# A change to a kernel

A Trainium2 kernel in raw Bass. Each change is traced through the code before it is run; then its result is given, and at the end why.

## The inputs

From the reference program:

~~~python
D_MODEL = 2048
BATCH = 1
SEQ = 512
DEPTH = 1
CHUNK = 64
D_RWKV = D_MODEL // 2
D_HGRN = D_MODEL - D_RWKV
RWKV_HEAD = 64
RWKV_HEADS = D_RWKV // RWKV_HEAD
DECAY_RANK = max(32, int(round(1.8 * D_RWKV ** 0.5 / 32)) * 32)
A_RANK = max(32, int(round(1.8 * D_RWKV ** 0.5 / 32)) * 32)
VRES_RANK = max(32, int(round(1.3 * D_RWKV ** 0.5 / 32)) * 32)
HGRN_EXPAND = 128
HGRN_HEADS = D_HGRN // HGRN_EXPAND
HGRN_HEAD_V = D_HGRN // HGRN_HEADS
RWKV_COLS = 4 * D_RWKV + DECAY_RANK + A_RANK
HGRN_COLS = 4 * D_HGRN
IN_COLS = RWKV_COLS + HGRN_COLS
ALPHA = (2 * DEPTH) ** 0.25
BETA = (8 * DEPTH) ** -0.25
LN_EPS = 1e-5
GN_EPS = 64e-5
RMS_EPS = 1e-5
LB_FLOOR = 1e-30
DEPTH_2 = 2
Q_BLOCK = 128
N_MIXERS = 2
EPS = 1e-6
A_HEADS = 16
A_NOPE = 128
A_ROPE = 64
A_QK = A_NOPE + A_ROPE
A_V = 128
A_Q_LORA = 512
A_KV_LORA = 512
A_WIDTH = A_HEADS * A_V
A_IN = A_Q_LORA + A_KV_LORA + A_ROPE + A_WIDTH
ROPE_THETA = 10000.0
B_HEADS = 8
B_HD = 128
B_V = 2 * B_HD
def setup_inputs(seed=0):
    out = dict(first_inputs(seed))
    for name, value in second_inputs(seed + 1).items():
        if name != "x":
            out[name + "_2"] = value
    return out
def setup_inputs(seed=0):
    import zlib
    import numpy as np
    out = dict(_drawn_inputs(seed))
    spreads = {}
    factors = {'w_decay_up': 8.0,
     'a0': 5.928,
     'k_k': 8.0,
     'k_a': 5.586,
     'ln_x_w': 5.898,
     'ln_x_b': 8.0,
     'g_norm_w': 4.612,
     'a_norm_2': 8.0,
     'a_q_norm_2': 8.0,
     'a_kv_norm_2': 8.0,
     'a_q_gain_2': 8.0,
     'a_k_gain_2': 8.0,
     'b_norm_2': 3.537,
     'b_q_gain_2': 6.818,
     'b_k_gain_2': 6.805,
     'b_lambda_q2_2': 11.087,
     'b_subln_2': 62.168,
     'b_lambda_k1_2': 4.473}
    for name, (base, spread) in spreads.items():
        noise = np.random.default_rng([zlib.crc32(name.encode()), seed]).standard_normal(out[name].shape)
        drawn = base * np.exp(spread * noise) if base else spread * noise
        out[name] = __import__('jax').numpy.asarray(drawn.astype(out[name].dtype))
    for name, factor in factors.items():
        out[name] = (out[name] * factor).astype(out[name].dtype)
    return out
~~~

## The kernel

This version passes the check below. Parts that the changes do not touch are left out, as marked.

~~~python
from contextlib import ExitStack
import numpy as np
import concourse.bass as bass
from concourse import mybir
ACT = mybir.ActivationFunctionType
ALU = mybir.AluOpType
AX = mybir.AxisListType
F32 = mybir.dt.float32
F32R = mybir.dt.float32r
I32 = mybir.dt.int32
P = 128
SEQ = 512
D_MODEL = 2048
KB = D_MODEL // P
TB = SEQ // P
# ... lines 16 to 18 left out
PAIRS = D_RWKV // P
# ... lines 20 to 65 left out
H_LEVELS = (64, 32, 16, 8, 4, 2, 1)
# ... lines 67 to 104 left out
CH_EYE, CH_LEVEL = 0, 2 * P
CH_RESET = CH_LEVEL + P * len(H_LEVELS)
CH_END = CH_RESET + SEQ
class Steps:
    def __init__(self, sem, names):
        self.sem, self.order, self.at = sem, names.split(), 0
        self.n = len(self.order)
        assert len(set(self.order)) == self.n
    def done(self, name, turn=0):
        return turn * self.n + (self.order.index(name) + 2)
# ... lines 115 to 122 left out
    def after(self, turns=1):
        return turns * self.n + 1
T_LORA = 0
T_RWKV = T_LORA + 1
T_HGRN = T_RWKV + 4 * PAIRS
T_OUT1 = T_HGRN + 4 * H_HEADS
# ... lines 129 to 145 left out
def tokens(ap, width):
    return ap.rearrange("p (c t) -> p c t", t=width)
def spread(ap, n, width):
    return ap.unsqueeze(2).to_broadcast([ap.shape[0], n, width])
def repeat(ap, n):
    return ap.unsqueeze(1).to_broadcast([ap.shape[0], n, ap.shape[1]])
# ... lines 152 to 154 left out
def build(nc, io):
    stack = ExitStack()
    with stack:
        sem = lambda name: stack.enter_context(nc.semaphore(name))
        steps_of = {"pe": [], "act": [], "dve": []}
        def steps(name, names):
            steps_of[name.split("_")[-1]].append(sem(name))
            return Steps(steps_of[name.split("_")[-1]][-1], names)
# ... lines 163 to 165 left out
        proj = [stack.enter_context(nc.psum_tensor(f"proj{b}", [P, 512], F32)) for b in range(4)]
# ... lines 167 to 206 left out
        tile_free = sem("tile_free")
# ... lines 208 to 234 left out
        def split_weights(pool):
            def split(s, unit, turn, pieces=PIECES):
# ... lines 237 to 242 left out
                for q in range(pieces):
                    pool.wait_ge(hi_done, PIECES * unit + q + 1)
                    pool.tensor_tensor(part(lo_v, s, q), part(raw_v, s, q), part(hi_v, s, q).bitcast(F32),
                                       ALU.subtract).then_inc(w_split, 1)
# ... lines 247 to 346 left out
        def start_act(act):
# ... lines 348 to 355 left out
            act.activation(half1[:, 0:N1], par1[:, 0:N1], ACT.Copy, scale=0.5).then_inc(S1_ACT.mark("half1"), 1)
            act.wait_ge(S1_DVE.sem, S1_DVE.done("lb_d"))
            act.activation(lbt[:, 16:24], lbt[:, 8:16], ACT.Exp).then_inc(S1_ACT.mark("e_lb"), 1)
            act.wait_ge(S1_DVE.sem, S1_DVE.done("lb_rest"))
            act.activation(lbt[:, 56:64], lbt[:, 40:48], ACT.Ln, scale=2.0 ** 60).then_inc(S1_ACT.mark("l_floor"), 1)
            act.activation(lbs[:, 8:16], lbt[:, 48:56], ACT.Ln).then_inc(S1_ACT.mark("l_rest"), 1)
            stage_end(act, 1, [(S1_ACT.sem, S1_ACT.after())])
        def start_dve(dve):
            for n in range(KB):
                dve.wait_ge(S1_ACT.sem, S1_ACT.done(f"hi{n}"))
                dve.tensor_tensor(x_blocks(1, n), tokens(work[n % 4][:, :], P), x_blocks(0, n).bitcast(F32),
                                  ALU.subtract).then_inc(S1_DVE.mark(f"lo{n}"), 1)
# ... lines 368 to 372 left out
            dve.tensor_tensor(lbt[:, 8:16], logits, lbt[:, 0:8], ALU.subtract).then_inc(S1_DVE.mark("lb_d"), 1)
# ... lines 374 to 378 left out
            dve.tensor_tensor(lbt[:, 0:8], lbt[:, 32:40], lbt[:, 32:40], ALU.subtract).then_inc(S1_DVE.mark("lb"), 1)
# ... lines 380 to 387 left out
            dve.tensor_tensor(lbs[:, 16:24], lbs[:, 8:16], lbs[:, 0:8], ALU.subtract).then_inc(S1_DVE.mark("l_diff"), 1)
            stage_end(dve, 1, [(S1_DVE.sem, S1_DVE.after())])
        RSQRT = "half_bits guess rx rh rw rv ry sx sh out_"
        def rsqrt_steps(dve, steps, turn, scratch, y, w, out, tag=""):
            n = out.shape[1]
            x, h = (scratch[:, k * n:(k + 1) * n] for k in range(2))
            done = lambda ins, name: ins.then_inc(steps.mark(tag + name), 1)
# ... lines 395 to 433 left out
        PR_DVE = steps("prep_dve", "d_k s_k kx d_r s_r a lw kt km L rk Lx ss " + RSQRT + " rsx K kkn kka B ends A R d_v s_v")
# ... lines 435 to 437 left out
        RW_DVE = steps("rw_dve", "bv mB0 mB1 mK0 mK1 tt1 tt2 T1 d_z s_z " +
                       lv("Y{0} X{0} T{0}").replace("Y2", "Y2 zz").replace(f" T{LEVELS[-1]}", "") + " " +
# ... lines 440 to 465 left out
        ends = small[:, 48:56]
# ... lines 467 to 469 left out
        HEADS = (slice(0, 64), slice(64, 128))
# ... lines 471 to 627 left out
        def rwkv_prep_act(act, p):
# ... lines 629 to 631 left out
            act.activation(a_gate, work[1][:, :], ACT.Tanh, bias=h1("a0", p), scale=0.5).then_inc(PR_ACT.mark("ta"), 1)
            act.activation(log_w, work[2][:, :], ACT.Tanh, bias=h1("w0", p), scale=0.5).then_inc(PR_ACT.mark("tw"), 1)
# ... lines 634 to 638 left out
            act.activation(e_inc, log_l, ACT.Exp).then_inc(PR_ACT.mark("einc"), 1)
            act.activation(e_neg, log_l, ACT.Exp, scale=-1.0).then_inc(PR_ACT.mark("eneg"), 1)
            yield
            need(PR_DVE, "Lx")
            act.activation(e_exc, e_exc, ACT.Exp).then_inc(PR_ACT.mark("eexc"), 1)
        def turn_heads(act, dst, bank):
            for q in range(2):
                for h in range(2):
                    ins = act.activation(dst.rearrange("p (b q d) -> p b q d", q=2, d=64)[HEADS[h], :, q],
                                         work[bank][:, :].rearrange("p (b h d) -> p b h d", h=2, d=64)[HEADS[q], :, h],
                                         ACT.Copy)
            return ins
        def rwkv_within_act(act, p):
# ... lines 652 to 656 left out
            act.activation(gate, sh[:, Z_], ACT.Tanh, scale=0.5).then_inc(RW_ACT.mark("tz"), 1)
        def rwkv_chunks_act(act, p, prep):
            need = lambda steps, name: act.wait_ge(steps.sem, steps.done(name, p))
            need(RW_DVE, f"X{LEVELS[-1]}")
            for c in range(1, NC_R - 1):
# ... lines 662 to 665 left out
                act.activation(st_d[:, :], st[:, old], ACT.Copy, scale=ends[:, c:c + 1])\
# ... lines 667 to 676 left out
        def rwkv_dve(dve):
            for j in range(4):
                ins = dve.memset(y[:, j * Y0:j * Y0 + 1], 0.0)
            ins.then_inc(LORA_DVE.mark("zero_y"), 1)
            dve.wait_ge(tile_free, T_LORA + 1)
            dve.wait_ge(LORA_DVE.sem, LORA_DVE.done("zero_y"))
            dve.tensor_tensor(diff, y_prev(0), yt(0), ALU.subtract).then_inc(LORA_DVE.mark("d"), 1)
# ... lines 684 to 694 left out
        def shift(dve, p, j, steps, name):
            dve.wait_ge(tile_free, T_RWKV + 4 * p + j + 1)
            dve.wait_ge(steps.sem, steps.so_far(p))
            dve.tensor_tensor(diff, y_prev(j), yt(j), ALU.subtract).then_inc(steps.mark("d_" + name), 1)
# ... lines 699 to 702 left out
        def rwkv_prep_dve(dve, p):
            need = lambda steps, name: dve.wait_ge(steps.sem, steps.done(name, p))
            chain = lambda: dve.wait_ge(PR_DVE.sem, PR_DVE.so_far(p))
            done = lambda ins, name: ins.then_inc(PR_DVE.mark(name), 1)
# ... lines 707 to 721 left out
            done(dve.tensor_scalar(k_mod, a_gate, 1.0, p1("k_a", p), ALU.subtract, ALU.mult), "kt")
# ... lines 723 to 733 left out
            done(dve.tensor_tensor(e_exc, log_l, log_w, ALU.subtract), "Lx")
# ... lines 735 to 758 left out
            done(dve.tensor_copy(ends, tokens(e_inc, 64)[:, :, 63]), "ends")
            done(dve.scalar_tensor_tensor(ar[:, :, 0, :], tokens(kk, 64), -1.0, tokens(e_exc, 64),
                                          ALU.mult, ALU.mult), "A")
            done(dve.tensor_tensor(ar[:, :, 1, :], tokens(sh[:, R_], 64), tokens(e_inc, 64), ALU.mult), "R")
            yield
            yield from shift(dve, p, V_, PR_DVE, "v")
        def rwkv_within_dve(dve, p):
            need = lambda steps, name: dve.wait_ge(steps.sem, steps.done(name, p))
            chain = lambda: dve.wait_ge(RW_DVE.sem, RW_DVE.so_far(p))
            done = lambda ins, name: ins.then_inc(RW_DVE.mark(name), 1)
# ... lines 769 to 772 left out
            for name, dst, banks in (("B", nb, (3, 1)), ("K", nk, (0, 2))):
                for half in range(2):
                    need(RW_PE, f"A{name}{half}")
                    done(dve.tensor_tensor(dst[:, 4 * half:4 * half + 4],
                                           work[banks[half]][:, :].rearrange("p (c x t) -> p c x t", c=4, x=2),
                                           mask_ar.unsqueeze(1).to_broadcast([P, 4, 2, 64]), ALU.mult),
# ... lines 779 to 788 left out
            for n, m in enumerate(LEVELS):
# ... lines 790 to 805 left out
        def rwkv_chunks_dve(dve, p, prep):
            need = lambda steps, name: dve.wait_ge(steps.sem, steps.done(name, p))
            chain = lambda: dve.wait_ge(RW_DVE.sem, RW_DVE.so_far(p))
            done = lambda ins, name: ins.then_inc(RW_DVE.mark(name), 1)
            need(RW_ACT, "Ks")
            for c in range(NC_R):
# ... lines 812 to 822 left out
                need(RW_PE, f"S{c}")
                new = slice(((c + 1) % 2) * 64, ((c + 1) % 2) * 64 + 64)
                if c == 0:
                    done(dve.tensor_scalar(st[:, new], work[0][:, 128:192], ends[:, 0:1], None, ALU.mult), f"S{c}")
                else:
                    need(RW_ACT, f"Sd{c}")
                    need(RW_PE, f"O{c - 1}")
                    done(dve.scalar_tensor_tensor(st[:, new], work[0][:, 128:192], ends[:, c:c + 1], st_d[:, :],
                                                  ALU.mult, ALU.add), f"S{c}")
                run(prep, PREP_DVE_OPS[c][2])
            run(prep, 1)
            need(RW_PE, f"O{NC_R - 1}")
            chain()
            done(dve.tensor_reduce(small[:, 24:32], tokens(work[3][:, :], 64), AX.X, ALU.add), "gmean")
            chain()
            done(dve.scalar_tensor_tensor(tokens(g_cen, 64), spread(small[:, 24:32], NC_R, 64), -1.0 / 64,
                                          tokens(work[3][:, :], 64), ALU.mult, ALU.add), "gcen")
            need(RW_ACT, "gsq")
            done(dve.tensor_reduce(small[:, 24:32], tokens(g_sq, 64), AX.X, ALU.add), "gvar")
            chain()
            done(dve.tensor_scalar(work[3][:, 0:8], small[:, 24:32], 1.0 / 64, GN_EPS, ALU.mult, ALU.add), "gvar2")
            rsqrt(dve, RW_DVE, p, work[3][:, 0:16], small[:, 24:32], small[:, 40:48], small[:, 32:40], "g_")
            chain()
            done(dve.tensor_tensor(tokens(g_cen, 64), tokens(g_cen, 64), spread(small[:, 32:40], NC_R, 64), ALU.mult),
                 "on")
            run(prep)
            need(RW_ACT, "back")
            done(dve.scalar_tensor_tensor(g_out, g_out, h1("gn_w", p), bonus, ALU.mult, ALU.add), "o1")
            chain()
            done(dve.scalar_tensor_tensor(mix_v[:, bass.ds(p, 1), :].rearrange("p a t -> p (a t)"), g_out, h1("gn_b", p),
                                          gate, ALU.add, ALU.mult), "out")
        class OutStage:
            def __init__(self, tag, number, unit, tile, source, o_hi, o_lo):
                self.number, self.unit, self.tile = number, unit, tile
                self.source, self.o_hi, self.o_lo = source, o_hi, o_lo
                self.hi = steps(f"{tag}_hi_act", " ".join(f"hi{k}" for k in range(KB)))
                self.lo = steps(f"{tag}_lo_dve", " ".join(f"lo{k}" for k in range(KB)))
                self.sum = sem(f"{tag}_sum")
        def out_half(pe, st_, i, j, h):
            unit, tile = st_.unit + 8 * i + 4 * h + j, st_.tile + 4 * i + j
            pe.wait_ge(w_split, PIECES * (unit + 1))
            if h == 0:
                pe.wait_ge(tile_free, tile - 3)
            s = (st_.unit + j) % SLOTS
            for k in range(UNIT_KB):
                b = h * UNIT_KB + k
                pe.wait_ge(st_.lo.sem, st_.lo.done(f"lo{b}"))
                mm = multiply(pe, proj[j % 4][:, :], hi_v[:, s, k], lo_v[:, s, k],
                              st_.o_hi[b], st_.o_lo[b], b == 0, b == KB - 1)
                if k == UNIT_KB - 1:
                    mm.then_inc(w_used, 1)
                yield
        def out_first_halves(pe, st_):
            for j in range(4):
                yield from out_half(pe, st_, 0, j, 0)
        def out_last_unit(st_, i, j):
            return st_.unit + 8 * i + 4 + j
        def out_weights(sp, st_, w):
            with sp.Fori(0, KB // 4) as i:
                for h in range(2):
                    for j in range(4):
                        slot = (st_.unit + j) % SLOTS
                        load_unit(sp, st_.unit + 8 * i + 4 * h + j, slot,
                                  [(raw_v[:, slot, 4 * q:4 * q + 4],
                                    w[k:k + 512, bass.ds((4 * i + j) * P, P)].rearrange("(k p) c -> p k c", p=P))
                                   for q, k in ((0, 1024 * h), (1, 1024 * h + 512))])
        def out_split_act(act, st_, blocks):
            for k in blocks:
                act.activation(st_.o_hi[k], st_.source[:, k], ACT.Copy).then_inc(st_.hi.mark(f"hi{k}"), 1)
        def out_split_dve(dve, st_, blocks):
            for k in blocks:
                dve.wait_ge(st_.hi.sem, st_.hi.done(f"hi{k}"))
                dve.tensor_tensor(st_.o_lo[k], st_.source[:, k], st_.o_hi[k].bitcast(F32),
                                  ALU.subtract).then_inc(st_.lo.mark(f"lo{k}"), 1)
        FIRST, LAST = range(UNIT_KB), range(UNIT_KB, KB)
        def flat(ap):
            return ap.rearrange("p a t -> p (a t)")
        o_hi4 = tokens(nc.alloc_sbuf_tensor_at("o_hi4", [P, KB * SEQ], F32R, offset=stage_start)[:, :], SEQ)
        o_lo4 = tokens(nc.alloc_sbuf_tensor_at("o_lo4", [P, KB * SEQ], F32R, offset=o_start)[:, :], SEQ)
        OUT1 = OutStage("out1", 4, U_OUT1, T_OUT1, mix_v, *([v[:, b] for b in range(KB)] for v in (o_hi4, o_lo4)))
# ... lines 903 to 910 stand in the diff
            hg_steps.append(f"Q{m} K{m}")
            hg_steps.append("att" if n == 0 else "m{0} a{0}".format(H_LEVELS[n - 1]))
        hg_steps.append("m1 a1 S1 S2 S3 ms " + RSQRT + " o1 out")
        HG_DVE = steps("hg_dve", " ".join(hg_steps))
        hgrn_consts = sem("hgrn_consts")
        a3 = Arena(nc, stage_start + 4 * UNIT_KB * SEQ, nc.sbuf_usable_end)
        c_hgrn = a3.take("c_hgrn", CH_END)
        hy = a3.take("hy", 4 * SEQ)
        hyt = tokens(hy[:, :], SEQ)
        sig = a3.take("sig", 2 * SEQ)
        ht = [a3.take(f"hg_tmp{n}", SEQ) for n in range(10)]
        de = [a3.take(f"decay{n}", SEQ) for n in range(2)]
        qe = [a3.take(f"q_level{n}", SEQ // 2) for n in range(2)]
        ke = [a3.take(f"k_level{n}", SEQ // 2) for n in range(2)]
        masked = a3.take("masked", SEQ // 2)
        att = a3.take("att", SEQ)
        i_t = a3.take("i_tok", SEQ)
        kd_t = a3.take("kd_tok", SEQ)
        hst = a3.take("h_state", 2 * P)
        h_small = a3.take("h_small", 3 * 4)
        HQ, HZ, HF, HI = range(4)
        def in_pairs(v):
            return v.rearrange("p (g q t) -> p g q t", q=2, t=P)
        def straight_and_back(v):
            v = in_pairs(v)
            return v[:, :, 0], v[:, :, 1, ::-1]
        def blocks(v, m, h):
            return v.rearrange("p g (x h m) -> p g x h m", h=2, m=m)[:, :, :, h]
        HGRN_COL = (0, 3 * D_HGRN, D_HGRN, 2 * D_HGRN)
        def hgrn_project(pe, h):
            for j in range(4):
                yield from project(pe, U_HGRN + 8 * h + 2 * j, T_HGRN + 4 * h + j, j, U_HGRN + 2 * j)
        def hgrn_pe(pe):
            part = hgrn_project(pe, 1)
            for parts in hgrn_mix_pe(pe, 0, 14):
                run(part, 2 * parts)
            run(part)
            with pe.Fori(2, H_HEADS) as i:
                part = hgrn_project(pe, i)
                for parts in hgrn_mix_pe(pe, i - 1):
                    run(part, 2 * parts)
                run(part)
            part = out_first_halves(pe, OUT1)
            for parts in hgrn_mix_pe(pe, H_HEADS - 1):
                run(part, 2 * parts)
            run(part)
            stage_end(pe, 3, [(HG_PE.sem, HG_PE.after(H_HEADS))])
        def hgrn_mix_pe(pe, h, before=12):
            need = lambda steps, name: pe.wait_ge(steps.sem, steps.done(name, h))
            yield 2
            pe.wait_ge(HG_DVE.sem, HG_DVE.after(h))
            pe.wait_ge(tile_free, T_HGRN + 4 * h + HI + 1)
            for name, src, bank in (("it", hyt[:, HI], 1), ("kd", ht[9][:, :], 2)):
                if name == "kd":
                    yield before - 2
                    need(HG_DVE, "kd")
                for c in range(TB):
                    mm = pe.transpose(work[bank][:, c * P:(c + 1) * P], src[:, c * P:(c + 1) * P], ident)
                mm.then_inc(HG_PE.mark(name), 1)
            for c in range(TB):
                cs = slice(c * P, (c + 1) * P)
                mm = pe.matmul(work[3][:, cs], ht[2][:, cs], sig[:, cs], start=True, stop=True)
            mm.then_inc(HG_PE.mark("diag"), 1)
            for n, m in enumerate(H_LEVELS):
                yield 2
                need(HG_DVE, f"K{m}")
                if n == 0:
                    need(HG_ACT, "kd")
                if n == 1:
                    need(HG_DVE, "att")
                if n >= 2:
                    need(HG_DVE, f"m{H_LEVELS[n - 2]}")
                for g in range(TB // 2):
                    gs = slice(g * P, (g + 1) * P)
                    mm = pe.matmul(work[2 + n % 2][:, gs], ke[n % 2][:, gs], qe[n % 2][:, gs], start=True, stop=True)
                mm.then_inc(HG_PE.mark(f"L{m}"), 1)
            for c in range(TB - 1):
                cs = slice(c * P, (c + 1) * P)
                mm = pe.matmul(work[1][:, cs], kd_t[:, cs], i_t[:, cs], start=True, stop=True)
            mm.then_inc(HG_PE.mark("KV"), 1)
            yield 2
            need(HG_DVE, "a1")
            for c in range(TB):
                cs = slice(c * P, (c + 1) * P)
                if c:
                    need(HG_DVE, f"S{c}")
                    pe.matmul(work[0][:, cs], hst[:, (c % 2) * P:(c % 2) * P + P], ht[5][:, cs],
                              start=True, stop=False)
                pe.matmul(work[0][:, cs], i_t[:, cs], att[:, cs], start=(c == 0), stop=True)\
                  .then_inc(HG_PE.mark(f"O{c}"), 1)
            yield 1
            need(HG_ACT, "osq")
            for b in range(TB):
                mm = pe.matmul(work[2][:, b:b + 1], ht[8][:, b * P:(b + 1) * P], ones[:, 0:1], start=True, stop=True)
            mm.then_inc(HG_PE.mark("ss"), 1)
            yield 2
            need(HG_DVE, "out_")
            for b in range(TB):
                mm = pe.transpose(work[3][:, b * P:(b + 1) * P], h_small[:, 4 + b:5 + b].to_broadcast([P, P]), ident)
            mm.then_inc(HG_PE.mark("inv"), 1)
        def hgrn_act(act):
            act.preload_act_table_set("natural_log_exp_and_others")
            act.dma_start(c_hgrn[:, :], io["c_hgrn"]).then_inc(hgrn_consts, 16)
            def take_tiles(h):
                for j in range(4):
                    tile_done(act, U_HGRN + 8 * h + 2 * j + 1)
                    if j == HI:
                        for q, out in enumerate(straight_and_back(hyt[:, j])):
                            ins = act.activation(out, in_pairs(proj[j][:, :])[:, :, q], ACT.Copy)
                    else:
                        ins = act.activation(hyt[:, j], proj[j][:, :], ACT.Copy)
                    ins.then_inc(tile_free, 1)
            take_tiles(0)
            with act.Fori(1, H_HEADS) as i:
                hgrn_mix_act(act, i - 1)
                take_tiles(i)
            hgrn_mix_act(act, H_HEADS - 1)
            OUT1.hi.marked_in_loop(UNIT_KB)
            stage_end(act, 3, [(HG_ACT.sem, HG_ACT.after(H_HEADS))])
        def hgrn_mix_act(act, h):
            need = lambda steps, name: act.wait_ge(steps.sem, steps.done(name, h))
            chain = lambda: act.wait_ge(HG_ACT.sem, HG_ACT.so_far(h))
            step = lambda name, out, in_, func, **kw: act.activation(out, in_, func, **kw)\
# ... lines 1034 to 1062 stand in the diff
            step("ekd", t[7], t[7], ACT.Exp)
            for n, m in enumerate(H_LEVELS):
                need(HG_DVE, f"D{m}")
                d_even, d_odd = halves(de[n % 2][:, :], m)
                e_even, e_odd = halves(work[n % 2][:, :], m)
                act.activation(e_odd, d_odd, ACT.Exp)
                step(f"E{m}", e_even, d_even, ACT.Exp, scale=-1.0)
                if n == 0:
                    need(HG_PE, "kd")
                    step("kd", kd_t[:, :], work[2][:, :], ACT.Copy)
            need(HG_PE, "O3")
            step("o", t[7], work[0][:, :], ACT.Copy)
            chain()
            step("osq", t[8], t[7], ACT.Square)
        def hgrn_dve(dve):
            dve.wait_ge(hgrn_consts, 16)
            with dve.Fori(0, H_HEADS) as h:
                hgrn_mix_dve(dve, h)
            OUT1.lo.marked_in_loop(UNIT_KB)
            stage_end(dve, 3, [(HG_DVE.sem, HG_DVE.after(H_HEADS))])
        def hgrn_mix_dve(dve, h):
            need = lambda steps, name: dve.wait_ge(steps.sem, steps.done(name, h))
            chain = lambda: dve.wait_ge(HG_DVE.sem, HG_DVE.so_far(h))
# ... lines 1086 to 1120 stand in the diff
                chain()
                done(dve.tensor_tensor(tokens(de[n % 2][:, :], 2 * m), b,
                                       b[:, :, m - 1:m].to_broadcast([P, SEQ // (2 * m), 2 * m]), ALU.subtract), f"D{m}")
            def add_level(n):
                m = H_LEVELS[n]
                need(HG_PE, f"L{m}")
                chain()
                done(dve.tensor_tensor(tokens(masked[:, :], P), tokens(work[2 + n % 2][:, 0:SEQ // 2], P),
                                       repeat(c_hgrn[:, CH_LEVEL + P * n:CH_LEVEL + P * (n + 1)], TB // 2), ALU.mult),
                     f"m{m}")
                _, odd = halves(att[:, :], m)
                chain()
                done(dve.tensor_tensor(odd, odd, masked[:, :].rearrange("p (x m) -> p x m", m=m), ALU.add), f"a{m}")
            differences(0)
            for n, m in enumerate(H_LEVELS):
                if n + 1 < len(H_LEVELS):
                    differences(n + 1)
                need(HG_ACT, f"E{m}")
                if n >= 2:
                    need(HG_PE, f"L{H_LEVELS[n - 2]}")
                e_odd = halves(work[n % 2][:, :], m)[1]
                q_odd = halves(sig[:, 0:SEQ], m)[1]
                done(dve.tensor_tensor(qe[n % 2][:, :].rearrange("p (x m) -> p x m", m=m), q_odd, e_odd, ALU.mult),
                     f"Q{m}")
                for q, e in enumerate(straight_and_back(work[n % 2][:, :])):
                    ins = dve.tensor_tensor(blocks(tokens(ke[n % 2][:, :], P), m, q), blocks(in_pairs(t[2])[:, :, q], m, q),
                                            blocks(e, m, q), ALU.mult)
                done(ins, f"K{m}")
                if n == 0:
                    need(HG_PE, "diag")
                    done(dve.tensor_tensor(tokens(att[:, :], 2 * P), tokens(work[3][:, :], 2 * P),
                                           repeat(c_hgrn[:, CH_EYE:CH_EYE + 2 * P], TB // 2), ALU.mult), "att")
                else:
                    add_level(n - 1)
            add_level(len(H_LEVELS) - 1)
            need(HG_PE, "KV")
            for c in range(1, TB):
                new = hst[:, (c % 2) * P:(c % 2) * P + P]
                kv = work[1][:, (c - 1) * P:c * P]
                if c == 1:
                    done(dve.tensor_copy(new, kv), "S1")
                else:
                    chain()
                    if c == 3:
                        need(HG_PE, "O1")
                    done(dve.scalar_tensor_tensor(new, hst[:, ((c - 1) % 2) * P:((c - 1) % 2) * P + P],
                                                  t[6][:, c * P - 1:c * P], kv, ALU.mult, ALU.add), f"S{c}")
            need(HG_PE, "ss")
            done(dve.tensor_scalar(work[2][:, 16:20], work[2][:, 0:4], 1.0 / P, RMS_EPS, ALU.mult, ALU.add), "ms")
            rsqrt(dve, HG_DVE, h, work[2][:, 16:24], h_small[:, 0:4], h_small[:, 8:12], h_small[:, 4:8])
            need(HG_PE, "inv")
            done(dve.tensor_tensor(t[9], t[7], work[3][:, :], ALU.mult), "o1")
            chain()
            done(dve.scalar_tensor_tensor(mix_v[:, bass.ds(PAIRS + h, 1), :].rearrange("p a t -> p (a t)"), t[9],
                                          p1("g_norm", h), sig[:, SEQ:2 * SEQ], ALU.mult, ALU.mult), "out")
        def token_sums(pe, bank, block, column):
            for b in range(TB):
                mm = pe.matmul(bank[:, bass.ds(column(b), 1)], block[:, b * P:(b + 1) * P], ones[:, 0:1],
                               start=True, stop=True)
            return mm
        STRIP = 32
        def strip(bank, row):
            return bank[row * STRIP:(row + 1) * STRIP, :]
        def row_sums(pe, bank, row, block, left=None, first=True, last=True):
            left = ones[:, 0:STRIP] if left is None else left
            return pe.matmul(strip(bank, row), left, block, start=first, stop=last)
        def rows_by_token(pe, bank, rows):
            pe.sem_inc(pe_waited, 1)
            for b in range(TB):
                mm = pe.transpose(bank[:, b * P:(b + 1) * P], rows[:, b * P:(b + 1) * P], ident)
            return mm
        def rows_in(bank, x, n):
            return bank[:, :].rearrange("p (b r z) -> p r b z", r=4, z=STRIP)[:, x:x + n, :, 0]
        def token_values(pe, bank, values):
            for b in range(TB):
                mm = pe.transpose(bank[:, b * P:(b + 1) * P], values[:, b:b + 1].to_broadcast([P, P]), ident)
            return mm
        a4 = Arena(nc, stage_start, nc.sbuf_usable_end)
        assert a4.at == OUT1.o_hi_at
        a4.at += 4 * KB * SEQ
# ... lines 1201 to 1240 left out
        def out1_dve(dve):
# ... lines 1242 to 1246 left out
            def add_tile(i, j):
# ... lines 1248 to 1260 left out
                dve.tensor_tensor(d4[:, :], res[:, c], work[1][:, :], ALU.subtract).then_inc(d_made, 1)
# ... lines 1262 to 1302 left out
        POS = steps("pos_dve", "pos chunk chunk2 ccol ccol2 mk0 mk1 mk2 mk3 ang t n r1 r2 r3 r4 clip "
# ... lines 1304 to 1310 left out
        MLA_BANK = lambda j: (j + 1) % 4
# ... lines 1312 to 1360 left out
        def lat_act(act):
            pos = io["positions_2"]
            act.dma_start(pos_i[:, :], pos.to_broadcast([P, SEQ])).then_inc(pos_loaded, 16)
            act.dma_start(pos_col_i[:, :], pos.rearrange("a (b t) -> t (a b)", t=P), allow_slow_non_contiguous=True)\
               .then_inc(pos_loaded, 16)
            for k in range(KB):
                act.wait_ge(LN_DVE.sem, LN_DVE.done(f"n{k}"))
                act.activation(mix_v[:, k], mix_v[:, k], ACT.Identity, bias=p2("ln_b", k)).then_inc(LN_ACT.mark(f"h{k}"), 1)
                act.wait_ge(LN_ACT.sem, LN_ACT.done(f"h{k}"))
                act.activation(xh[k], mix_v[:, k], ACT.Copy, scale=p2("a_norm", k)).then_inc(LN_ACT.mark(f"hi{k}"), 1)
# ... lines 1371 to 1376 left out
            def gate_tanhs(i):
                for j in range(4):
                    act.wait_ge(tile_free, T_GATE + 4 * i + j + 1)
                    act.activation(g_tanh[j % 2][:, :], g_raw[j % 2][:, :], ACT.Tanh, scale=0.5).then_inc(gate_tanh, 1)
            gate_tanhs(0)
            act.wait_ge(POS.sem, POS.done("clip"))
# ... lines 1383 to 1408 left out
        def lat_dve(dve):
            chain = lambda: dve.wait_ge(LN_DVE.sem, LN_DVE.so_far())
            done = lambda ins, name: ins.then_inc(LN_DVE.mark(name), 1)
# ... lines 1412 to 1417 left out
            done(dve.scalar_tensor_tensor(n_small[:, 32:36], ed2, LN_EPS, n_small[:, 16:20], ALU.add, ALU.subtract), "var")
# ... lines 1419 to 1424 left out
            def low(k):
                dve.wait_ge(LN_ACT.sem, LN_ACT.done(f"hi{k}"))
                done(dve.scalar_tensor_tensor(xl[k], mix_v[:, k], p2("a_norm", k), xh[k].bitcast(F32),
                                              ALU.mult, ALU.subtract), f"lo{k}")
            for k in range(KB):
                done(dve.tensor_tensor(mix_v[:, k], res[:, k], work[2][:, :], ALU.subtract), f"c{k}")
# ... lines 1431 to 1455 left out
            done = lambda ins, name: ins.then_inc(POS.mark(name), 1)
# ... lines 1457 to 1469 left out
            def reduce(out, names):
                for k, (name, part) in enumerate(zip(names, TWO_PI_PARTS)):
# ... lines 1472 to 1474 left out
            ts("n", n, n, MAGIC, None, ALU.subtract)
            reduce(sin[:, :], ("r1", "r2", "r3", "r4"))
            ts("clip", sin[:, :], sin[:, :], 3.1415925, -3.1415925, ALU.min, ALU.max)
            ts("t2", n, ang, float(0.5 / np.pi), 0.25, ALU.mult, ALU.add)
            ts("n2", n, n, MAGIC, MAGIC, ALU.add, ALU.subtract)
# ... lines 1480 to 1543 left out
        def latent_norm(dve, x, name):
            chain = lambda: dve.wait_ge(LN2_DVE.sem, LN2_DVE.so_far())
            done = lambda ins, step: ins.then_inc(LN2_DVE.mark(step), 1)
# ... lines 1547 to 1559 left out
        def latent_low(dve, k):
            dve.wait_ge(LN2_ACT.sem, LN2_ACT.done(f"hi{k}"))
            dve.tensor_tensor(lat_lo[:, k], normed(k), lat_hi[:, k].bitcast(F32), ALU.subtract)\
# ... lines 1563 to 1585 left out
        MA_DVE = steps("mla_dve", "qc qs qrr ms msk " + RSQRT + " lq0 k0 kr0 lqr0 lk0 lkr0 k1 kr1 " +
                       piped("sc{0} nb{0}", "rec{0} p{0}", "g{0}", (1, 0, 2))
                       .replace("nb0", "nb0 lq1").replace("nb1", "nb1 lk1").replace("nb2", "nb2 lqr1").replace("nb3", "nb3 lkr1"))
# ... lines 1589 to 1603 left out
        kr_hi = [a6.over(f"mla_k_rope_hi{h}", at, SEQ, F32R)[:, :] for h, at in enumerate((r_all_at, lat_sq_at))]
# ... lines 1605 to 1634 left out
        def mla_project(pe, i):
            unit, tile = U_MLA + 4 * i, T_MLA + 7 * i
            for j in range(7):
# ... lines 1638 to 1640 left out
                for n, k in enumerate(BLOCKS_OF[j]):
# ... lines 1642 to 1761 left out
        def mla_heads_act(act, p, split=lambda blocks: None):
# ... lines 1763 to 1791 left out
            for k in pipe:
                if k < HB:
                    need(MA_DVE, f"nb{k}")
                    act.activation(m_e[k % 2][:, :], m_sc[k % 2][:, :], ACT.Exp, bias=m_row[:, 2 + k % 2:3 + k % 2],
                                   scale=m_small[:, k:k + 1], accum_out=m_row[:, 4 + k % 2:5 + k % 2])\
# ... lines 1797 to 1813 left out
        def take_tile(dve, p, j):
# ... lines 1815 to 1821 left out
            if j == 2:
                dve.wait_ge(MA_ACT.sem, MA_ACT.done("sq2", p))
                ins = dve.tensor_scalar(dst, proj[MLA_BANK(j)][:, :], p2("q_rope"), None, ALU.mult)
            else:
                ins = dve.tensor_copy(dst, proj[MLA_BANK(j)][:, :])
            ins.then_inc(tile_free, 1)
# ... lines 1828 to 1830 left out
        def mla_heads_dve(dve, p, take_next, split=lambda blocks: None):
            need = lambda steps, name: dve.wait_ge(steps.sem, steps.done(name, p))
            chain = lambda: dve.wait_ge(MA_DVE.sem, MA_DVE.so_far(p))
            done = lambda ins, name: ins.then_inc(MA_DVE.mark(name), 1)
# ... lines 1835 to 1852 left out
            def low(out, x, high, name):
                need(MA_ACT, "h" + name)
                done(dve.tensor_tensor(out, x, high.bitcast(F32), ALU.subtract), "l" + name)
# ... lines 1856 to 1950 left out
        def norm_b_high(act, blocks):
            for k in blocks:
                act.activation(xh[k], mix_v[:, k], ACT.Copy, scale=p2("b_norm", k)).then_inc(NB_ACT.mark(f"hi{k}"), 1)
        def norm_b_low(dve, blocks):
            for k in blocks:
                dve.wait_ge(NB_ACT.sem, NB_ACT.done(f"hi{k}"))
                dve.scalar_tensor_tensor(xl[k], mix_v[:, k], p2("b_norm", k), xh[k].bitcast(F32),
                                         ALU.mult, ALU.subtract).then_inc(NB_DVE.mark(f"lo{k}"), 1)
# ... lines 1959 to 1981 left out
        dq_lo, dk_lo = ([a11.over(f"diff_{x}_lo{c}", dq_at + 4 * SEQ * (2 * n + c), SEQ, F32R) for c in range(2)]
                        for n, x in enumerate("qk"))
# ... lines 1984 to 2015 left out
        DP_DVE = steps("dist_dve", "l1 l2 qk sub pos chunk chunkf col colc colcf " +
# ... lines 2017 to 2021 left out
        DI_ACT = steps("diff_act", "sq0 sq1 sq2 sq3 rows vt0 vt1 hq0 hq1 t0 hk0 hk1 t1 " + dpiped("ea{0} eb{0}", "pT{0}", "o{0}") + " osq0 osq1")
# ... lines 2023 to 2035 left out
        def diff_pe(pe):
# ... lines 2037 to 2047 left out
            pe.wait_ge(DP_DVE.sem, DP_DVE.done("l2"))
# ... lines 2049 to 2086 left out
        def diff_heads_pe(pe, p):
            need = lambda steps, name: pe.wait_ge(steps.sem, steps.done(name, p))
            for k in dpipe:
                if k < TB:
                    qs = slice(k * P, (k + 1) * P)
                    for c, x in enumerate("ab"):
# ... lines 2093 to 2128 left out
        def diff_act(act):
            pos = io["positions_2"]
            act.dma_start(d_pos_i[:, :], pos.to_broadcast([P, SEQ])).then_inc(dpos_loaded, 16)
# ... lines 2132 to 2136 left out
            for b in range(TB):
                act.activation(dist[:, b], d_pos[:, :], ACT.Abs, bias=d_col[:, b:b + 1]).then_inc(DP_ACT.mark(f"d{b}"), 1)
            act.wait_ge(DP_PE.sem, DP_PE.done("lam"))
            act.activation(lam[:, 2:4], work[2][:, 0:2], ACT.Exp).then_inc(DP_ACT.mark("lexp"), 1)
# ... lines 2141 to 2148 left out
        def diff_heads_act(act, p, before_scores=lambda: None):
            need = lambda steps, name: act.wait_ge(steps.sem, steps.done(name, p))
            act.wait_ge(DI_DVE.sem, DI_DVE.after(p))
            for j, x in enumerate((d_q[0], d_q[1], d_k[0], d_k[1])):
# ... lines 2153 to 2162 left out
            def gate_tanh_of(x):
                act.wait_ge(tile_free, T_DIFF + 8 * p + 7 + x)
                act.activation(d_gt[:, :], d_gr[:, :], ACT.Tanh, scale=0.5).then_inc(DI_ACT.mark(f"t{x}"), 1)
# ... lines 2166 to 2171 left out
            for k in dpipe:
                if k < TB:
                    for c, x in enumerate("ab"):
# ... lines 2175 to 2177 left out
                        act.activation(d_e[c][:, :], d_sc[c][:, :], ACT.Exp, bias=d_row[:, 2 + c:3 + c],
                                       scale=d_small[:, 4 * c + k:4 * c + k + 1], accum_out=d_row[:, 4 + c:5 + c])\
# ... lines 2180 to 2190 left out
            for x in range(2):
                act.activation(d_sq[x][:, :], d_v[:, x * SEQ:(x + 1) * SEQ], ACT.Square).then_inc(DI_ACT.mark(f"osq{x}"), 1)
        def diff_dve(dve):
# ... lines 2194 to 2196 left out
            done = lambda ins, name: ins.then_inc(DP_DVE.mark(name), 1)
# ... lines 2198 to 2222 left out
            done(dve.tensor_tensor(lam[:, 4:5], lam[:, 2:3], lam[:, 3:4], ALU.subtract), "lam")
# ... lines 2224 to 2231 left out
        def diff_heads_dve(dve, p, before_scores=lambda: None):
            need = lambda steps, name: dve.wait_ge(steps.sem, steps.done(name, p))
            chain = lambda: dve.wait_ge(DI_DVE.sem, DI_DVE.so_far(p))
            done = lambda ins, name: ins.then_inc(DI_DVE.mark(name), 1)
# ... lines 2236 to 2246 left out
            for j, dst in enumerate((d_q[0][:, :], d_q[1][:, :], d_k[0][:, :], d_k[1][:, :], d_v[:, 0:SEQ],
# ... lines 2248 to 2258 left out
            def low(c, out, x, high, name):
                need(DI_ACT, f"h{name}{c}")
                done(dve.tensor_tensor(out[c][:, :], x[c][:, :], high[c][:, :].bitcast(F32), ALU.subtract), f"l{name}{c}")
# ... lines 2262 to 2272 left out
            for k in dpipe:
                if 1 <= k <= TB:
                    need(DI_ACT, f"eb{k - 1}")
# ... lines 2276 to 2284 left out
                    done(dve.scalar_tensor_tensor(d_p[:, :], d_e[0][:, :], d_row[:, 6:7], d_e[1][:, :],
                                                  ALU.mult, ALU.subtract), f"p{k - 1}")
                if k < TB:
                    for c, x in enumerate("ab"):
# ... lines 2289 to 2295 left out
                        done(dve.tensor_reduce(d_row[:, c:c + 1], d_sc[c][:, :], AX.X, ALU.max), f"mx{x}{k}")
# ... lines 2297 to 2421 left out
def kernel(**inputs):
# ... lines 2423 to 2426 left out
    for name, table in zip(("c_common", "c_rwkv", "c_hgrn"), constants()):
# ... lines 2428 to 2433 left out
~~~

## The check

Each version is built for the chip and then run in the instruction-level simulator with its race detector on. The run must end, and the outputs must be finite and agree with the reference within bounds. A version can fail by a data race, a semaphore race, a deadlock, NaN or inf, wrong values, a read of memory that it has not written, or a refusal by the build. The simulator fills memory that was never written with NaN and refuses most reads of bytes that still belong to an earlier tile.

## Change 1, to the kernel above

~~~diff
--- before.py
+++ after.py
@@ -903,8 +903,8 @@
         OUT1.o_hi_at = stage_start
         hl = lambda text: " ".join(text.format(m) for m in H_LEVELS)
         HG_PE = steps("hg_pe", "it kd diag " + hl("L{0}") + " KV O0 O1 O2 O3 ss inv")
-        HG_ACT = steps("hg_act", "e l s af ef lf it k dd e2 l2 eb ekd " + hl("E{0}").replace("E64", "E64 kd") + " o osq")
-        hg_steps = ["clip qz ls lsn mx lf b qh dl kd D64"]
+        HG_ACT = steps("hg_act", "af ef lf dd e2 l2 e l s k it eb ekd " + hl("E{0}").replace("E64", "E64 kd") + " o osq")
+        hg_steps = ["ls lsn clip mx lf b dl qz kd qh D64"]
         for n, m in enumerate(H_LEVELS):
             if n + 1 < len(H_LEVELS):
                 hg_steps.append(f"D{H_LEVELS[n + 1]}")
@@ -1034,29 +1034,30 @@
                 .then_inc(HG_ACT.mark(name), 1)
             t = [x[:, :] for x in ht]
             lb_col = lambda n: lbs[:, bass.ds(8 * n + h, 1)]
+            act.wait_ge(tile_free, T_HGRN + 4 * h + HF + 1)
+            step("af", t[0], hyt[:, HF], ACT.Abs)
+            chain()
+            step("ef", t[0], t[0], ACT.Exp, scale=-1.0)
+            chain()
+            step("lf", t[0], t[0], ACT.Ln, bias=1.0)
             act.activation(flat(o_hi4[:, bass.ds(h, 1), :]), flat(mix_v[:, bass.ds(h, 1), :]), ACT.Copy)\
                .then_inc(OUT1.hi.sem, 1)
+            need(HG_DVE, "ls")
+            step("dd", t[3], t[1], ACT.Abs, bias=lb_col(2))
+            chain()
+            step("e2", t[3], t[3], ACT.Exp, scale=-1.0)
+            chain()
+            step("l2", t[3], t[3], ACT.Ln, bias=1.0)
             need(HG_DVE, "clip")
             step("e", sig[:, :], sig[:, :], ACT.Exp, scale=-1.0)
             chain()
             step("l", sig[:, :], sig[:, :], ACT.Ln, bias=1.0)
             chain()
             step("s", sig[:, :], sig[:, :], ACT.Exp, scale=-1.0)
-            act.wait_ge(tile_free, T_HGRN + 4 * h + HF + 1)
-            step("af", t[0], hyt[:, HF], ACT.Abs)
-            chain()
-            step("ef", t[0], t[0], ACT.Exp, scale=-1.0)
-            chain()
-            step("lf", t[0], t[0], ACT.Ln, bias=1.0)
+            need(HG_DVE, "lsn")
+            step("k", t[2], t[2], ACT.Exp, bias=lb_col(1))
             need(HG_PE, "it")
             step("it", i_t[:, :], work[1][:, :], ACT.Copy)
-            need(HG_DVE, "lsn")
-            step("k", t[2], t[2], ACT.Exp, bias=lb_col(1))
-            step("dd", t[3], t[1], ACT.Abs, bias=lb_col(2))
-            chain()
-            step("e2", t[3], t[3], ACT.Exp, scale=-1.0)
-            chain()
-            step("l2", t[3], t[3], ACT.Ln, bias=1.0)
             need(HG_DVE, "b")
             step("eb", t[6], t[4], ACT.Exp)
             need(HG_DVE, "dl")
@@ -1086,35 +1087,37 @@
             done = lambda ins, name: ins.then_inc(HG_DVE.mark(name), 1)
             t = [x[:, :] for x in ht]
             lb_col = lambda n: lbs[:, bass.ds(8 * n + h, 1)]
+            need(HG_ACT, "lf")
+            chain()
+            done(dve.scalar_tensor_tensor(t[1], hyt[:, HF], 0.0, t[0], ALU.min, ALU.subtract), "ls")
+            chain()
+            for q, out in enumerate(straight_and_back(t[2])):
+                ins = dve.tensor_tensor(out, in_pairs(t[1])[:, :, q], in_pairs(hyt[:, HF])[:, :, q], ALU.subtract)
+            done(ins, "lsn")
             dve.wait_ge(tile_free, T_HGRN + 4 * h + 2)
-            chain()
             done(dve.tensor_scalar(sig[:, :], hy[:, 0:2 * SEQ], -40.0, None, ALU.max), "clip")
             dve.wait_ge(OUT1.hi.sem, h + 2)
             part = lambda v: flat(v[:, bass.ds(h, 1), :])
             dve.tensor_tensor(part(o_lo4), part(mix_v), part(o_hi4).bitcast(F32), ALU.subtract).then_inc(OUT1.lo.sem, 1)
+            need(HG_ACT, "dd")
+            dve.wait_ge(HG_DVE.sem, HG_DVE.done("lsn", h))
+            done(dve.tensor_scalar(t[1], t[1], lb_col(1), lb_col(0), ALU.add, ALU.max), "mx")
+            need(HG_ACT, "l2")
+            chain()
+            done(dve.tensor_tensor(t[1], t[1], t[3], ALU.add), "lf")
+            chain()
+            done(dve.tensor_tensor_scan(t[4], c_hgrn[:, CH_RESET:CH_RESET + SEQ], t[1], 0.0, ALU.mult, ALU.add), "b")
+            chain()
+            ends = tokens(t[4], P)[:, :, P - 1:P].to_broadcast([P, TB, P])
+            done(dve.tensor_tensor(tokens(t[7], P), ends, tokens(t[4], P), ALU.subtract), "dl")
             need(HG_ACT, "s")
             done(dve.tensor_tensor(sig[:, :], sig[:, :], hy[:, 0:2 * SEQ], ALU.mult), "qz")
-            need(HG_ACT, "lf")
-            done(dve.scalar_tensor_tensor(t[1], hyt[:, HF], 0.0, t[0], ALU.min, ALU.subtract), "ls")
-            chain()
-            for q, out in enumerate(straight_and_back(t[2])):
-                ins = dve.tensor_tensor(out, in_pairs(t[1])[:, :, q], in_pairs(hyt[:, HF])[:, :, q], ALU.subtract)
-            done(ins, "lsn")
-            need(HG_ACT, "dd")
-            done(dve.tensor_scalar(t[1], t[1], lb_col(1), lb_col(0), ALU.add, ALU.max), "mx")
-            need(HG_ACT, "l2")
-            chain()
-            done(dve.tensor_tensor(t[1], t[1], t[3], ALU.add), "lf")
-            chain()
-            done(dve.tensor_tensor_scan(t[4], c_hgrn[:, CH_RESET:CH_RESET + SEQ], t[1], 0.0, ALU.mult, ALU.add), "b")
-            need(HG_ACT, "eb")
-            done(dve.tensor_tensor(t[5], sig[:, 0:SEQ], t[6], ALU.mult), "qh")
-            ends = tokens(t[4], P)[:, :, P - 1:P].to_broadcast([P, TB, P])
-            done(dve.tensor_tensor(tokens(t[7], P), ends, tokens(t[4], P), ALU.subtract), "dl")
             need(HG_ACT, "ekd")
             for q, left in enumerate(straight_and_back(t[7])):
                 ins = dve.tensor_tensor(in_pairs(t[9])[:, :, q], in_pairs(t[2])[:, :, q], left, ALU.mult)
             done(ins, "kd")
+            chain()
+            done(dve.tensor_tensor(t[5], sig[:, 0:SEQ], t[6], ALU.mult), "qh")
             def differences(n):
                 m = H_LEVELS[n]
                 b = tokens(t[4], 2 * m)
~~~

### Trace

1. Hunks in order. Hunk 1 reorders the names of HG_ACT and HG_DVE, so every `done(...)` number moves. Hunk 2 (ACT) moves af/ef/lf to the front of the head, then the `o_hi4` copy, then dd/e2/l2 (dd now waits `"ls"`, before `"lsn"`), then e/l/s, k, it. Hunk 3 (DVE) puts ls/lsn first, then clip, lo, mx, lf, b, dl, qz, kd, qh; one `chain()` moves to ls, mx gets an explicit wait, and qh loses its `need(HG_ACT, "eb")`. Buffers: t[0] to t[7], t[9], sig, hy, o_hi4, o_lo4. No shape or bank changes.

2. Do the name lists match issue order? `done` is turn*n + index + 2. ACT issues af ef lf dd e2 l2 e l s k it eb ekd, then E64, kd, E32...; the new string reads the same. DVE issues ls lsn clip mx lf b dl qz kd qh, then `differences(0)` marks D64; the list is "ls lsn clip mx lf b dl qz kd qh D64". Within a head, ACT lf is 4, dd 5, l2 7, s 10, ekd 14; DVE ls is 2, lsn 3, clip 4, b 7, dl 8, kd 10. Numbers and increments agree.

3. Deadlock, head 0. After `take_tiles(0)` tile_free covers HF, so ACT runs af, ef, lf (4). DVE ls waits 4, then lsn and clip follow. The hi copy has no wait in front, so `dve.wait_ge(OUT1.hi.sem, h + 2)` is met. dd needs ls; mx needs dd; lf on DVE needs l2; then b and dl. ACT e needs clip, already issued without needing ACT beyond lf. k needs lsn. `it` needs PE `it`, which waits only `HG_DVE.after(h)` and tile_free. eb needs b, ekd needs dl, qz needs s, kd needs ekd, qh follows kd. No cycle. A middle head, h=4, repeats this with 4n added; h=7 differs only by the OUT1 filler on PE.

4. Can dd read t[1] while lsn also uses it? lsn reads `in_pairs(t[1])` and dd reads t[1], two reads. The writer mx stands behind `need(HG_ACT, "dd")` and `HG_DVE.done("lsn", h)`, so both readers are finished. The explicit wait replaces the order formerly carried through dd's wait on lsn. Clip, after lsn, can push the count to 4, but it is a later increment from the same strict-FIFO engine, so the value 3 still means lsn.

5. ACT now begins a head without any DVE wait. What does af overwrite? t[0] alone; its only printed reader is DVE ls of the previous head, and ACT has since waited D1 of that head, numbered far above ls. ef and lf have chains. dd's t[3] was last read by DVE "lf" of the previous head, also below D1. At h=0 af follows `take_tiles(0)`, which already writes this arena.

6. Clip lost its direct `chain()`. sig was read by "out" of head h-1 on DVE. ls now has `chain()` in front, so head h-1's out has completed before ls and thus before clip. PE's diag read of sig was waited in head h-1 by `need(HG_PE, "diag")`. The same wait frees t[2] for lsn, whose other reader is DVE itself.

7. RAW after the moves. lsn has a chain after ls. Scan b has a chain after lf. dl formerly got b through eb; there is now a `chain()` between b and dl. dl writes t[7], read earlier by osq on ACT; PE ss waits osq and DVE waits ss, before out. ACT ekd still follows `need(HG_DVE, "dl")`.

8. qh reads t[6] with no wait on eb. eb is ACT 13 and ekd 14, and kd's `need(HG_ACT, "ekd")` stands before qh on the same queue, so eb is covered. The in-place qz product is covered by the `chain()` before qh. t[5]'s former PE readers finished before O3, then osq and ss.

9. kd reads t[2] from ACT k (11), below ekd 14. PE diag reads sig and ht[2] after its wait on DVE kd (10); qz is 9, so sig holds the product. PE reads ht[5] only after a1, well past qh. Moving qh after kd exposes no PE reader.

10. hy and PSUM. `take_tiles(i)` rewrites hy after O3 of the previous head, which depends on a1, past ls, lsn and qz. `it` drains work[1] before E32 writes it, and E32 waits on D32, which DVE issues behind `need(HG_ACT, "ekd")`; work[1] and work[2] are otherwise guarded as printed. The Exp, Ln and Abs set preload is unchanged, and operands stay the same, so values do too.

11. Nothing found open. The riskiest new access is qh's read of t[6] without its eb wait, closed by `need(HG_ACT, "ekd")`. The early ACT start is closed by `need(HG_DVE, "ls")` and the D waits. `so_far` and `mark` are left out, but they are used here as elsewhere. The forecast is a pass.

Verdict before the run: it passes the check (chance of passing: 95 in 100).

### Result

The version passed the check. It also gave the right result on a Trainium2 chip.

## Why change 1 passed

A near version failed with a data race:

~~~text
RaceCondition: Single-core race (core 0)
READ(hg_tmp4_113) without proper synchronization with prior op WRITE(hg_tmp4_113) which is DVE instruction #823, but this READ is only synchronized with DVE instructions through #822.
Prior Instruction I-15047 : DVE TensorScalarPtr wait:S[hg_dve]>=R[DVE_tmp_15044] out=[dt.float32@hg_tmp4_113_set:[[512, 128], [1, 512]]] in=[dt.float32@c_hgrn_106_set+1152:[[1664, 128], [1, 512]], 0, dt.float32@hg_tmp1_110_set:[[512, 128], [1, 512]]] op0=AluOpType.mult reverse0=False op1=AluOpType.add reverse1=False apply_transpose=False is_tensor_scalar_addr=False is_scalar_tensor_tensor=True is_tensor_tensor_scan=True negate_second_output=False  update:S[hg_dve]++1
[cut]
~~~

From that version to this one:

~~~diff
--- before.py
+++ after.py
@@ -1108,4 +1108,5 @@
             chain()
             done(dve.tensor_tensor_scan(t[4], c_hgrn[:, CH_RESET:CH_RESET + SEQ], t[1], 0.0, ALU.mult, ALU.add), "b")
+            chain()
             ends = tokens(t[4], P)[:, :, P - 1:P].to_broadcast([P, TB, P])
             done(dve.tensor_tensor(tokens(t[7], P), ends, tokens(t[4], P), ALU.subtract), "dl")
~~~

The easiest place to break was `dl`, which reads t[4] (`hg_tmp4`). The scan `b` writes t[4] on the same engine. The old order hid this dependency: between `b` and `dl` stood `need(HG_ACT, "eb")` for `qh`, and `eb` itself waits on `b`, so DVE learned that `b` was complete. The change moves `qh` behind `kd`, drops that wait and puts `dl` directly after the scan. The new `chain()` between them now keeps the order.

The two versions differ in that one line. The near version's message names the write as a scan into `hg_tmp4_113`, DVE instruction #823, while the read is synchronized only through #822. That fits the `chain()` before the scan, which covers `lf`. The message as printed does not name the reading instruction; it is `dl`, since the one differing line stands directly before it, `eb` waits on `b`, and each `D` step in `differences` has its own `chain()`.

The message reports an instance of a rule on the Trainium skill's VectorE page: on DVE, program order and the DRAIN do not make a same-engine read-after-write safe, and a semaphore wait, as here, does. This version passed the check and gave the right result on a chip; the near version on a chip is not run.

For `qh` itself the loss of the `eb` wait is harmless: it reads t[6] after `need(HG_ACT, "ekd")`, and `ekd` (14) follows `eb` (13).

The trace in hindsight. Step 7 decided it: "dl formerly got b through eb; there is now a `chain()`". The near run confirms that line as load-bearing, though step 11 ranked the t[6] read as riskier.

Four false details, all harmless.
Step 1: "every `done(...)` number moves"; `eb` (13) and `ekd` (14) keep theirs, as does every name from E64 on in HG_ACT and from D64 on in HG_DVE.
Step 3: "h=7 differs only by the OUT1 filler on PE"; its ACT body is also emitted after the loop, with no `take_tiles` behind it.
Step 5: "its only printed reader is DVE ls"; ACT `ef` and `lf` also read t[0], in place.
Step 6: "whose other reader is DVE itself"; ACT `k` also reads t[2], ordered through `ekd`.

The recounted step numbers hold. Steps 2 to 10 lean on the unprinted `mark` and `so_far`, and step 3 also on the unprinted `project`; the pass settles those doubts for this check.

To carry over. When a reorder on VectorE removes a wait on another engine, check whether that wait also proved an earlier VectorE write complete; if a reader of that write remains and no other wait before it proves the write complete, it needs a wait or an explicit drain.
